# A change to a kernel

A Trainium2 kernel in Tile for eight cores. Each change is traced through the code before it is run; then its result is given, and at the end why.

## The inputs

From the reference program:

~~~python
D_MODEL = 1024
BATCH = 1
SEQ = 1024
DEPTH = 1
MIX_WIDTH = D_MODEL
CONV_WIDTH = MIX_WIDTH // 2
CONV_GROUPS = 8
CONV_GROUP_DIM = CONV_WIDTH // CONV_GROUPS
CONV_K = 3
SB_WIDTH = MIX_WIDTH - CONV_WIDTH
SB_HEADS = 8
SB_HEAD_DIM = SB_WIDTH // SB_HEADS
Q_BLOCK = 128
PROJ_WIDTH = 3 * CONV_WIDTH + 3 * SB_WIDTH
N_GROUPS = 4
EXPERTS_PER_GROUP = 8
N_EXPERTS = N_GROUPS * EXPERTS_PER_GROUP
TOP_K = 2
D_EXPERT = D_MODEL // 2
DISPATCH_BLOCK = 256
EPS = 1e-6
kernel_name = "hymba_conv_stickbreak_hiermoe"
_drawn_inputs = setup_float32
def setup_float32(seed: int = 0) -> dict:
    key = jax.random.key(0)
    ks = jax.random.split(key, 20)
    f32 = jnp.float32
    nrm = lambda k, shape, s: jax.random.normal(k, shape, f32) * s
    gain = lambda k, shape: 1.0 + 0.02 * jax.random.normal(k, shape, f32)
    return {
        "x": jax.random.normal(ks[0], (BATCH, SEQ, D_MODEL), f32),
        "norm_mix_w": gain(ks[1], (DEPTH, D_MODEL)),
        "w_in": nrm(ks[2], (DEPTH, D_MODEL, PROJ_WIDTH), D_MODEL ** -0.5),
        "conv_w": nrm(ks[3], (DEPTH, CONV_K, CONV_WIDTH), CONV_K ** -0.5),
        "q_norm_w": gain(ks[4], (DEPTH, SB_HEAD_DIM)),
        "k_norm_w": gain(ks[5], (DEPTH, SB_HEAD_DIM)),
        "group_norm_conv_w": gain(ks[6], (DEPTH, CONV_GROUPS, CONV_GROUP_DIM)),
        "group_norm_attn_w": gain(ks[7], (DEPTH, SB_HEADS, SB_HEAD_DIM)),
        "w_out": nrm(ks[8], (DEPTH, MIX_WIDTH, D_MODEL), MIX_WIDTH ** -0.5),
        "norm_ffn_w": gain(ks[9], (DEPTH, D_MODEL)),
        "w_group": nrm(ks[10], (DEPTH, D_MODEL, N_GROUPS), D_MODEL ** -0.5),
        "b_group": nrm(ks[11], (DEPTH, N_GROUPS), 0.01),
        "w_expert": nrm(ks[12], (DEPTH, D_MODEL, N_EXPERTS), D_MODEL ** -0.5),
        "b_expert": nrm(ks[13], (DEPTH, N_EXPERTS), 0.01),
        "w1": nrm(ks[14], (DEPTH, N_EXPERTS, D_MODEL, D_EXPERT), D_MODEL ** -0.5),
        "w3": nrm(ks[15], (DEPTH, N_EXPERTS, D_MODEL, D_EXPERT), D_MODEL ** -0.5),
        "w2": nrm(ks[16], (DEPTH, N_EXPERTS, D_EXPERT, D_MODEL), D_EXPERT ** -0.5),
    }
def setup_float32(seed=0):
    import zlib
    import numpy as np
    out = dict(_drawn_inputs(seed))
    spreads = {}
    factors = {'q_norm_w': 4.857,
     'k_norm_w': 4.541,
     'group_norm_conv_w': 3.256,
     'group_norm_attn_w': 3.355,
     'norm_ffn_w': 3.024,
     'b_group': 6.345,
     'b_expert': 5.432}
    for name, (base, spread) in spreads.items():
        noise = np.random.default_rng([zlib.crc32(name.encode()), seed]).standard_normal(out[name].shape)
        drawn = base * np.exp(spread * noise) if base else spread * noise
        out[name] = __import__('jax').numpy.asarray(drawn.astype(out[name].dtype))
    for name, factor in factors.items():
        out[name] = (out[name] * factor).astype(out[name].dtype)
    return out
def setup_inputs():
    return {k: jnp.asarray(v).astype(jnp.bfloat16) for k, v in setup_float32(0).items()}
~~~

## The kernel

This version passes the check below. Parts that the changes do not touch are left out, as marked.

~~~python
import concourse.bass as bass
import concourse.tile as tile
from concourse import mybir
from concourse.kernels.custom_comms.operand import get_peer_info
from concourse.libnrt import ArmIdentity
BF = mybir.dt.bfloat16
F32 = mybir.dt.float32
I32 = mybir.dt.int32
F16 = mybir.dt.float16
ALU = mybir.AluOpType
ACTF = mybir.ActivationFunctionType
AX = mybir.AxisListType
GROUPS = [list(range(8))]
EPS = 1e-6
C8 = ("core_a", "core_b", "hbm")
NS = 96
JS = (128, 128, 64)
JT = len(JS)
JC = sum(JS)
CORES = {}
for _k in range(128):
    _a = ArmIdentity(_k, n=128)
    CORES[_a.logical] = _a.pa
def input_shard_spec():
    return {
        "conv_w": (None, None, C8),
        "group_norm_conv_w": (None, C8, None),
        "group_norm_attn_w": (None, C8, None),
    }
def kernel(tc, ins, outs):
    nc = tc.nc
    out = outs[0]
    x = ins["x"][0]
    w_in = ins["w_in"][0]
    w_out = ins["w_out"][0]
    pid = nc.sync.partition_id()
    xh_dram = nc.dram_tensor("xh_all", [1024, 1024], BF)
    cpool_cm = tc.sbuf_pool(name="const", bufs=1)
    cp = cpool_cm.__enter__()
    wpool_cm = tc.sbuf_pool(name="weights", bufs=1)
    wp = wpool_cm.__enter__()
    front_cm = tc.sbuf_pool(name="front", bufs=1)
    fp = front_cm.__enter__()
    work_cm = tc.sbuf_pool(name="work", bufs=2)
    wk = work_cm.__enter__()
    win = fp.tile([128, 8, 384], BF, name="win")
    seg = [1536, 2048, 0, 512, 1024, 2560]
    w2t = wp.tile([128, 8, 4, 512], BF, name="w2t")
    w2f = w2t[:].rearrange("p e m f -> p (e m f)")
    xt = [w2f[:, i * 1024:(i + 1) * 1024] for i in range(8)]
    rows = cp.tile([24, 128], BF, name="rows")
    brow = cp.tile([1, 512], BF, name="brow")
    nc.sync.dma_start(out=xt[0], in_=x[0:128, :])
    for s, b in enumerate(seg):
        nc.sync.dma_start(
            out=win[:, :, s * 64:(s + 1) * 64],
            in_=w_in[:, bass.ds(pid * 64 + b, 64)].rearrange("(k p) c -> p k c", p=128),
        )
    nc.scalar.dma_start(out=rows[0:8, :], in_=ins["norm_mix_w"][0].rearrange("(k p) -> k p", p=128))
    nc.scalar.dma_start(out=rows[8:16, :], in_=ins["norm_ffn_w"][0].rearrange("(k p) -> k p", p=128))
    nc.scalar.dma_start(out=rows[16:17, 0:64], in_=ins["group_norm_conv_w"][0])
    nc.scalar.dma_start(out=rows[16:17, 64:128], in_=ins["group_norm_attn_w"][0])
    nc.scalar.dma_start(out=brow[0:1, 0:64], in_=ins["conv_w"][0, 1:2, :])
    nc.scalar.dma_start(out=brow[0:1, 64:128], in_=ins["conv_w"][0, 0:1, :])
    nc.scalar.dma_start(out=brow[0:1, 128:192], in_=ins["conv_w"][0, 2:3, :])
    nc.scalar.dma_start(out=brow[0:1, 192:256], in_=ins["q_norm_w"][:, :])
    nc.scalar.dma_start(out=brow[0:1, 256:320], in_=ins["k_norm_w"][:, :])
    nc.scalar.dma_start(out=brow[0:1, 320:324], in_=ins["b_group"][:, :])
    nc.scalar.dma_start(out=brow[0:1, 324:356], in_=ins["b_expert"][:, :])
    for i in range(1, 8):
        nc.sync.dma_start(out=xt[i], in_=x[i * 128:(i + 1) * 128, :])
    wout = wp.tile([128, 8, 1024], BF, name="wout")
    nc.sync.dma_start(out=wout[0:64], in_=w_out[0:512, :].rearrange("(c p) d -> p c d", p=64))
    nc.sync.dma_start(out=wout[64:128], in_=w_out[512:1024, :].rearrange("(c p) d -> p c d", p=64))
    wr = cp.tile([128, 8, 36], BF, name="wr")
    nc.scalar.dma_start(out=wr[:, :, 0:4], in_=ins["w_group"][0].rearrange("(k p) c -> p k c", p=128))
    nc.scalar.dma_start(out=wr[:, :, 4:36], in_=ins["w_expert"][0].rearrange("(k p) c -> p k c", p=128))
    xown = cp.tile([128, 1024], BF, name="xown")
    nc.sync.dma_start(out=xown[:], in_=x[bass.ds(pid * 128, 128), :])
    w1s, w3s, w2s = [], [], []
    w13 = wp.tile([128, 8, 8, 512], BF, name="w13")
    for e in range(4):
# ... lines 83 to 85 left out
        w3s.append(b)
        nc.sync.dma_start(out=a, in_=ins["w1"][0, bass.ds(pid * 4 + e, 1)].rearrange("o (k p) h -> p (o k) h", p=128))
        nc.sync.dma_start(out=b, in_=ins["w3"][0, bass.ds(pid * 4 + e, 1)].rearrange("o (k p) h -> p (o k) h", p=128))
    for e in range(4, 8):
        nc.sync.dma_start(out=w2t[:, e], in_=ins["w2"][0, bass.ds(pid // 2 * 8 + e, 1), :, bass.ds(pid % 2 * 512, 512)].rearrange("o (k p) h -> p (o k) h", p=128))
    pidv = nc.vector.partition_id()
    zb = cp.tile([128, 128], BF, name="zb")
    nc.gpsimd.memset(zb[:], 0.0)
    ob = cp.tile([128, 128], BF, name="ob")
    nc.gpsimd.memset(ob[:], 1.0)
    zf = cp.tile([128, 128], F32, name="zf")
    nc.gpsimd.memset(zf[:], 0.0)
    def diag(name, base, src, dt):
        t = cp.tile([128, 128], dt, name=name)
        nc.gpsimd.affine_select(out=t[:], in_=src[:], pattern=[[1, 128]], compare_op=ALU.not_equal,
                                fill=1.0, base=base, channel_multiplier=-1)
        return t
    identb = diag("identb", 0, zb, BF)
    identf = diag("identf", 0, zf, F32)
# ... lines 105 to 108 left out
    maskb = cp.tile([128, 128], BF, name="maskb")
    nc.gpsimd.affine_select(out=maskb[:], in_=zb[:], pattern=[[-1, 128]], compare_op=ALU.is_gt,
                            fill=-30000.0, base=0, channel_multiplier=1)
    tri = cp.tile([128, 128], BF, name="tri")
    nc.gpsimd.affine_select(out=tri[:], in_=ob[:], pattern=[[1, 128]], compare_op=ALU.is_gt,
                            fill=0.0, base=0, channel_multiplier=-1)
    iota16 = cp.tile([128, JC + 64], F16, name="iota16")
    nc.gpsimd.iota(iota16[:, 0:JC], pattern=[[1, JC]], base=0, channel_multiplier=0, allow_small_or_imprecise_dtypes=True)
    nc.gpsimd.iota(iota16[:, JC:], pattern=[[1, 64]], base=JC - 64, channel_multiplier=0, allow_small_or_imprecise_dtypes=True)
    pidx = cp.tile([128, 1], F32, name="pidx")
    nc.gpsimd.iota(pidx[:], pattern=[[1, 1]], base=0, channel_multiplier=1, allow_small_or_imprecise_dtypes=True)
    tbase = cp.tile([128, 8], F32, name="tbase")
    nc.gpsimd.iota(tbase[:], pattern=[[128, 8]], base=0, channel_multiplier=0, allow_small_or_imprecise_dtypes=True)
    mhalf = cp.tile([128, 8], F32, name="mhalf")
    nc.gpsimd.memset(mhalf[:], -0.5)
    def rsq(dst, src):
        n = src.shape[-1]
        nc.gpsimd.tensor_tensor(out=dst, in0=src, in1=mhalf[:, 0:n], op=ALU.pow)
    ps_cm = tc.psum_pool(name="psA", bufs=1)
    pp = ps_cm.__enter__()
    def warm(pool, cnt, name):
        w = pool.tile([128, 512], F32, name=name, bufs=8 if name == "bank" else 1)
        for _ in range(cnt):
            nc.tensor.matmul(w[:, 0:128], zb[:], zb[:], start=True, stop=True)
    warm(pp, 60, "bank")
    vecs = cp.tile([128, 24], F32, name="vecs")
    pv = pp.tile([128, 512], F32, name="bank", bufs=8)
    nc.tensor.matmul(pv[:, 0:17], rows[0:17, :], identb[0:17, 0:17], start=True, stop=True)
    nc.vector.tensor_copy(out=vecs[:, 0:17], in_=pv[:, 0:17])
    bc = cp.tile([128, 512], F32, name="bc")
    pb = pp.tile([128, 512], F32, name="bank", bufs=8)
    nc.tensor.matmul(pb[:, 0:356], ob[0:1, :], brow[0:1, 0:356], start=True, stop=True)
    nc.vector.tensor_copy(out=bc[:, 0:356], in_=pb[:, 0:356])
    gqk = cp.tile([128, 64], F32, name="gqk")
    nc.vector.tensor_mul(out=gqk[:], in0=bc[:, 192:256], in1=bc[:, 256:320])
    w3c = bc[:, 0:192].rearrange("p (i c) -> p i c", i=3)
    gn = vecs[:, 16:17]
    Wh = fp.tile([128, 8, 384], BF, name="Wh")
    Wl = fp.tile([128, 8, 384], BF, name="Wl")
    for k in range(8):
        nc.scalar.activation(out=Wh[:, k], in_=win[:, k], func=ACTF.Copy, scale=vecs[:, k:k + 1])
        nc.vector.scalar_tensor_tensor(out=Wl[:, k], in0=win[:, k], scalar=vecs[:, k:k + 1], in1=Wh[:, k],
                                       op0=ALU.mult, op1=ALU.subtract)
    wrg = cp.tile([128, 8, 36], F32, name="wrg")
    for k in range(8):
        nc.gpsimd.tensor_scalar(out=wrg[:, k], in0=wr[:, k], scalar1=vecs[:, 8 + k:9 + k], scalar2=None, op0=ALU.mult)
    QKT = fp.tile([128, 8, 3, 128], BF, name="QKT")
    ytx = cp.tile([128, 8, 256], BF, name="ytx")
    yrx = cp.tile([128, 8, 256], BF, name="yrx")
    msx = fp.tile([128, 8], F32, name="msx")
    rstd = fp.tile([128, 8], F32, name="rstd")
    Ths, Tls, dvs, prs_, yns, scs = [], [], [], [], [], []
    W = [{} for _ in range(8)]
    def stats(lo, hi):
        for i in range(lo, hi):
            jx = wk.tile([128, 1024], BF, name="jx", bufs=1)
            nc.scalar.activation(out=jx[:], in_=xt[i], func=ACTF.Square, scale=1.0 / 32, accum_out=msx[:, i:i + 1])
        nc.gpsimd.tensor_scalar(out=msx[:, lo:hi], in0=msx[:, lo:hi], scalar1=EPS, scalar2=None, op0=ALU.add)
        rsq(rstd[:, lo:hi], msx[:, lo:hi])
    def a1(i):
        pT = pp.tile([128, 8, 128], BF, name="bank", bufs=8)
        for k in range(8):
            nc.tensor.transpose(pT[:, k], xt[i][:, k * 128:(k + 1) * 128], identb[:])
        xT = wk.tile([128, 8, 128], BF, name="xT", bufs=3)
        nc.vector.tensor_copy(out=xT[:], in_=pT[:])
        W[i]["xT"] = xT
    def a2(i, l):
        if l == 0:
            W[i]["pj"] = pp.tile([128, 512], F32, name="bank", bufs=8)
        pj, xT = W[i]["pj"], W[i]["xT"]
        w = (Wh, Wl)[l]
        for k in range(8):
            nc.tensor.matmul(pj[:, 0:384], xT[:, k], w[:, k], start=(l == 0 and k == 0), stop=(l == 1 and k == 7))
        if l == 1:
            pr = wk.tile([128, 576], F32, name="pr", bufs=3)
            nc.scalar.activation(out=pr[:, 0:384], in_=pj[:, 0:384], func=ACTF.Copy, scale=rstd[:, i:i + 1])
            W[i]["pr"] = pr
    def b1(i):
        pr = W[i]["pr"]
        st = wk.tile([128, 2], F32, name="st")
        sq = wk.tile([128, 2, 64], F32, name="sq")
# ... lines 190 to 192 left out
        rqk = wk.tile([128, 2], F32, name="rqk")
        rsq(rqk[:], st[:])
        W[i]["rqk"] = rqk
        u = wk.tile([128, 64], F32, name="u")
        nc.gpsimd.tensor_mul(out=u[:], in0=pr[:, 192:256], in1=pr[:, 256:320])
        W[i]["u"] = u
    def b2(i):
        pr, rqk, u = W[i]["pr"], W[i]["rqk"], W[i]["u"]
        kn = wk.tile([128, 64], F32, name="kn")
        nc.vector.scalar_tensor_tensor(out=kn[:], in0=pr[:, 64:128], scalar=rqk[:, 1:2], in1=gqk[:],
                                       op0=ALU.mult, op1=ALU.mult)
        qk = wk.tile([128, 3, 128], BF, name="qk")
# ... lines 205 to 214 left out
        Th = fp.tile([128, 192], BF, name=f"Th{i % 4}")
        Tl = fp.tile([128, 192], BF, name=f"Tl{i % 4}")
        nc.scalar.copy(out=Th[:], in_=pr[:, 320:512])
        W[i]["Th"], W[i]["Tl"] = Th, Tl
    def b2t(i):
        nc.vector.tensor_sub(out=W[i]["Tl"][:], in0=W[i]["pr"][:, 320:512], in1=W[i]["Th"][:])
    def b3q(i):
        qk = W[i]["qk"]
        pq = pp.tile([128, 3, 128], BF, name="bank", bufs=8)
        for a in range(3):
            nc.tensor.transpose(pq[:, a], qk[:, a], identb[:])
        nc.scalar.copy(out=QKT[:, i], in_=pq[:])
    def b3s(i):
        Th, Tl = W[i]["Th"], W[i]["Tl"]
        sh = pp.tile([128, 128], F32, name="bank", bufs=8)
        nc.tensor.matmul(sh[:], S1[:], Th[:, 0:128], start=True, stop=False)
        if i > 0:
            Ph, Pl = W[i - 1]["Th"], W[i - 1]["Tl"]
            nc.tensor.matmul(sh[:], E1[:], Ph[:, 0:128], start=False, stop=False)
            nc.tensor.matmul(sh[:], E1[:], Pl[:, 0:128], start=False, stop=False)
            nc.tensor.matmul(sh[:, 64:128], E2[:], Ph[:, 128:192], start=False, stop=False, skip_group_check=True)
            nc.tensor.matmul(sh[:, 64:128], E2[:], Pl[:, 128:192], start=False, stop=False, skip_group_check=True)
        nc.tensor.matmul(sh[:, 64:128], S2[:], Th[:, 128:192], start=False, stop=False, skip_group_check=True)
        nc.tensor.matmul(sh[:, 64:128], S2[:], Tl[:, 128:192], start=False, stop=False, skip_group_check=True)
        nc.tensor.matmul(sh[:], S1[:], Tl[:, 0:128], start=False, stop=True)
        W[i]["sh"] = sh
    def b4(i):
        pr, sh = W[i]["pr"], W[i]["sh"]
        dv = fp.tile([128, 64], F32, name=f"dv{i}")
        nc.vector.tensor_sub(out=dv[:], in0=sh[:, 0:64], in1=pr[:, 320:384])
        yn = wk.tile([128, 128], F32, name="yn", bufs=8)
        sc = wk.tile([128, 2], F32, name="sc", bufs=8)
        nc.vector.tensor_add(out=yn[:, 0:64], in0=sh[:, 64:128], in1=pr[:, 512:576])
        nc.gpsimd.tensor_mul(out=yn[:, 0:64], in0=yn[:, 0:64], in1=pr[:, 128:192])
        W[i]["dv"], W[i]["yn"], W[i]["sc"] = dv, yn, sc
    def b5(i):
        yn, sc = W[i]["yn"], W[i]["sc"]
        sq3 = wk.tile([128, 64], F32, name="sq3")
        nc.vector.tensor_tensor_reduce(out=sq3[:], in0=yn[:, 0:64], in1=yn[:, 0:64], scale=1.0 / 64, scalar=EPS,
                                       op0=ALU.mult, op1=ALU.add, accum_out=sc[:, 0:1])
        rcc = wk.tile([128, 1], F32, name="rcc")
        rsq(rcc[:], sc[:, 0:1])
        nc.gpsimd.tensor_scalar(out=yn[:, 0:64], in0=yn[:, 0:64], scalar1=rcc[:, 0:1], scalar2=None, op0=ALU.mult)
    units = []
    for i in range(8):
        n = (i + 1) * 128
        units += [(i, 512, n), (i, 0, 512)] if n > 512 else [(i, 0, n)]
    U = [{} for _ in units]
    def c1(j):
# ... lines 264 to 269 left out
        z = pp.tile([128, 512], F32, name="bank", bufs=8)
        qs = QKT[:, i, 0]
        zz = z[:, 0:m].rearrange("p (t s) -> p t s", s=128)
        nc.tensor.matmul(zz, qs, QKT[:, ka:kb_, 1], start=True, stop=False)
        if hi_k == n:
            nc.tensor.matmul(z[:, m - 128:m], identb[:], maskb[:], start=False, stop=False, skip_group_check=True)
        nc.tensor.matmul(zz, qs, QKT[:, ka:kb_, 2], start=False, stop=True)
        kap = wk.tile([128, 512], F32, name="kap")
        nc.scalar.activation(out=kap[:, 0:m], in_=z[:, 0:m], func=ACTF.Sigmoid, scale=-0.125)
        U[j]["kap"] = kap
    def c1s(j):
        if not 0 <= j < len(units):
            return
        i, lo_k, hi_k = units[j]
        m = hi_k - lo_k
        kap = U[j]["kap"]
        Pt = wk.tile([128, 512], F32, name="Pt", bufs=3)
        U[j]["Pt"] = Pt
        init = 1.0 if hi_k == (i + 1) * 128 else U[j - 1]["Pt"][:, 0:1]
        nc.vector.tensor_tensor_scan(out=Pt[:, 0:m][:, ::-1], data0=kap[:, 0:m][:, ::-1],
                                     data1=kap[:, 0:m][:, ::-1], initial=init, op0=ALU.mult, op1=ALU.bypass)
    def c2(j):
        if not 0 <= j < len(units):
            return
        i, lo_k, hi_k = units[j]
        m = hi_k - lo_k
        Pt = U[j]["Pt"]
        hi = wk.tile([128, 512], F32, name="hi", bufs=3)
        pt = pp.tile([128, 512], F32, name="bank", bufs=8)
        for kb in range(m // 128):
            nc.tensor.transpose(pt[:, kb * 128:(kb + 1) * 128], Pt[:, kb * 128:(kb + 1) * 128], identf[:])
        nc.scalar.activation(out=hi[:, 0:m], in_=pt[:, 0:m], func=ACTF.Copy, bias=-1.0)
        U[j]["pt"], U[j]["hi"] = pt, hi
    def c3(j):
        if not 0 <= j < len(units):
            return
        i, lo_k, hi_k = units[j]
        if hi_k == (i + 1) * 128:
            W[i]["op"] = pp.tile([128, 512], F32, name="bank", bufs=8)
            W[i]["done"] = 0
        hi = U[j]["hi"]
        o = W[i]["op"][:, 0:64]
        for kb in range((hi_k - lo_k) // 128):
            hs_ = hi[:, kb * 128:(kb + 1) * 128]
            dv = W[lo_k // 128 + kb]["dv"]
            nc.tensor.matmul(o, hs_, dv[:], start=(W[i]["done"] == 0), stop=(W[i]["done"] == i))
            W[i]["done"] += 1
    def last_tile(j):
        return units[j][0] if 0 <= j < len(units) and units[j][1] == 0 else -1
    def d1(i):
        sc = W[i]["sc"]
        of = wk.tile([128, 64], F32, name="of", bufs=3)
        nc.vector.tensor_copy(out=of[:], in_=W[i]["op"][:, 0:64])
        W[i]["of"] = of
        o = of[:]
        jo = wk.tile([128, 64], F32, name="jo")
        nc.vector.tensor_tensor_reduce(out=jo[:], in0=o, in1=o, scale=1.0 / 64, scalar=EPS,
                                       op0=ALU.mult, op1=ALU.add, accum_out=sc[:, 1:2])
        rc = wk.tile([128, 1], F32, name="rc")
        rsq(rc[:], sc[:, 1:2])
        W[i]["rc"] = rc
    def d1m(i):
        nc.vector.tensor_scalar(out=W[i]["yn"][:, 64:128], in0=W[i]["of"][:], scalar1=W[i]["rc"][:, 0:1],
                                scalar2=None, op0=ALU.mult)
    def d2(i):
        py = W[i]["op"][:, 128:256]
        nc.tensor.transpose(py, W[i]["yn"][:], identf[:])
        nc.scalar.activation(out=ytx[:, i, 0:128], in_=py, func=ACTF.Copy, scale=gn)
        nc.vector.scalar_tensor_tensor(out=ytx[:, i, 128:256], in0=py, scalar=gn, in1=ytx[:, i, 0:128],
                                       op0=ALU.mult, op1=ALU.subtract)
    EN = mybir.EngineType
    stats(0, 2)
    with tc.manual_schedule(engines={EN.PE, EN.Activation, EN.DVE, EN.Pool}):
        a1(0)
        a1(1)
        def on(f, i, *r):
            if 0 <= i < 8:
                f(i, *r)
        pend = []
        def slot_x(j):
            c1(j + 1)
            c2(j - 1)
            c1s(j)
        def slot_y(j):
            if pend and pend[0][0] <= j - 2:
                d2(pend.pop(0)[1])
            c3(j - 2)
            for p in pend:
                if p[0] == j - 1:
                    d1m(p[1])
            i = last_tile(j - 2)
            if i >= 0:
                d1(i)
                pend.append((j, i))
        slots = {2: [-1], 3: [0], 4: [1], 5: [2], 6: [3, 4], 7: [5, 6]}
        for s_ in range(8):
# ... lines 366 to 369 left out
            if sl:
                slot_x(sl[0])
            on(b2, t)
            a2(s_, 1)
            on(b2t, t)
            on(a1, s_ + 2)
            if sl:
                slot_y(sl[0])
            on(b3q, t)
            on(b3s, t)
            on(b4, t)
            if len(sl) > 1:
                slot_x(sl[1])
                slot_y(sl[1])
            on(b5, t)
            if s_ % 2 == 0 and s_ < 6:
                stats(s_ + 2, s_ + 4)
        b1(7)
        slot_x(7)
        b2(7)
        b2t(7)
        slot_y(7)
        b3q(7)
        b3s(7)
        b4(7)
        b5(7)
        for j in range(8, 14):
            slot_x(j)
            slot_y(j)
        d1m(7)
        d2(6)
        d2(7)
    ps_cm.__exit__(None, None, None)
    with tc.collective(replica_groups=GROUPS, shared_outs=[yrx[:]], sems=1) as cc:
        inc = cc.remote_dma_broadcast_einops(yrx[:], ytx[:], remote_sem=cc.sems[0], rearrange="R p S f -> S p R f")
        cc.wait_inc(cc.sems[0], inc, acquire=[yrx[:]])
    for e in (2, 3, 1, 0):
        nc.sync.dma_start(out=w2t[:, e], in_=ins["w2"][0, bass.ds(pid // 2 * 8 + e, 1), :, bass.ds(pid % 2 * 512, 512)].rearrange("o (k p) h -> p (o k) h", p=128))
    work_cm.__exit__(None, None, None)
    front_cm.__exit__(None, None, None)
    mid_cm = tc.sbuf_pool(name="mid", bufs=1)
    mp = mid_cm.__enter__()
    psb_cm = tc.psum_pool(name="psB", bufs=1)
    pq = psb_cm.__enter__()
    ex_cm = tc.sbuf_pool(name="ex", bufs=2)
    ep = ex_cm.__enter__()
    def bank():
        return pq.tile([128, 512], F32, name="bank", bufs=8)
    man_cm = tc.manual_schedule(engines={mybir.EngineType.PE, mybir.EngineType.Activation, mybir.EngineType.DVE,
                                         mybir.EngineType.Pool})
    man_cm.__enter__()
    HF = 4 * NS + 4
    X1A = mp.tile([128, 2112], F32, name="X1A")
    x1 = X1A[:, 0:1024]
    x1T = X1A[:, 1024:2048].rearrange("p (k t) -> p k t", k=8)
    land = mp.tile([128, 24 * HF], BF, name="land")
    xs = [land[:, h * 4096:(h + 1) * 4096].rearrange("p (r f) -> p r f", r=8) for h in range(2)]
    xb = [mp.tile([128, 512], BF, name=f"xb{h}") for h in range(2)]
    xh_rows = xh_dram[:].rearrange("(r p) f -> p r f", p=128)
    itx = mp.tile([128, 8, 8], F32, name="itx")
    irx = mp.tile([128, 8, 8], F32, name="irx")
    cols = mp.tile([128, 5, 8, 8], BF, name="cols")
    c4 = cols[:, 0:4]
    hx = [mp.tile([128, HF], BF, name=f"hx{e}") for e in range(4)]
    tokc = mp.tile([128, 8, 2], BF, name="tokc")
    ss2 = mp.tile([128, 2], F32, name="ss2")
    jk = mp.tile([128, 512], BF, name="jk")
    lg = mp.tile([128, 36], F32, name="lg")
    elm = mp.tile([128, 4, 8], F32, name="elm")
    sel = mp.tile([128, 32], F32, name="sel")
    elc = mp.tile([128, 32], F32, name="elc")
    ge = mp.tile([128, 32], F32, name="ge")
    mx8 = mp.tile([128, 8], F32, name="mx8")
    ms2, r2, gmx, gsum, pg, vs = [mp.tile([128, 1], F32, name=n) for n in ("ms2", "r2", "gmx", "gsum", "pg", "vs")]
    gs, gmask, sg1, sg2, gx, gneg = [mp.tile([128, 4], F32, name=n) for n in ("gs", "gmask", "sg1", "sg2", "gx", "gneg")]
    gtx = cp.tile([128, 37], F32, name="gtx")
    gall = cp.tile([128, 8, 37], F32, name="gall")
# ... lines 447 to 450 left out
    nc.gpsimd.tensor_copy(out=tokc[:, :, 0:1].rearrange("p t o -> p (t o)"), in_=tbase[:])
    nc.gpsimd.tensor_copy(out=tokc[:, :, 1:2].rearrange("p t o -> p (t o)"), in_=pidx[:, 0:1].broadcast_to([128, 8]))
    nc.gpsimd.tensor_copy(out=cols[:, :, :, 0:2], in_=tokc[:].unsqueeze(1).broadcast_to([128, 5, 8, 2]))
    nc.gpsimd.memset(cols[:, 4, :, 2], 1.0)
    nc.gpsimd.memset(cols[:, 4, :, 3], 0.0)
    for e in range(4):
        nc.gpsimd.memset(hx[e][:, 4 * NS:HF], 0.0)
    warm(pq, 48, "bank")
    with tc.collective(replica_groups=GROUPS, shared_outs=[xs[0], xs[1], irx[:]], sems=3) as cc:
        def wo(xp, h, lo, hi):
            for i in range(lo, hi):
                r, l = i // 2, i % 2
                nc.tensor.matmul(xp[:], yrx[:, r, l * 128:(l + 1) * 128],
                                 wout[:, r, h * 512:(h + 1) * 512], start=(i == 0), stop=(i == 15))
        def x1half(h, xp):
            sl = slice(h * 512, (h + 1) * 512)
            nc.vector.tensor_add(out=x1[:, sl], in0=xp[:], in1=xown[:, sl])
            nc.scalar.copy(out=xb[h][:], in_=x1[:, sl])
            inc = cc.remote_dma_broadcast_einops(xs[h], xb[h][:], remote_sem=cc.sems[h], repeat="R p f -> S p R f")
            cc.wait_inc(cc.sems[h], inc, acquire=[xs[h]])
            for rr in ((0, 4), (4, 8)):
                if h == 1 and rr[0] == 0:
                    nc.sync.dma_start(out=xh_rows[:, 4:8, 0:512], in_=xs[0][:, 4:8])
                if h == 1 or rr[0] == 0:
                    nc.sync.dma_start(out=xh_rows[:, rr[0]:rr[1], sl], in_=xs[h][:, rr[0]:rr[1]])
            nc.scalar.activation(out=jk[:], in_=x1[:, sl], func=ACTF.Square, scale=1.0 / 32, accum_out=ss2[:, h:h + 1])
        def x1turn(h):
            pt = pq.tile([128, 4, 128], F32, name="bank", bufs=8)
            for k in range(4):
                nc.tensor.transpose(pt[:, k], x1[:, (4 * h + k) * 128:(4 * h + k + 1) * 128], identf[:])
            nc.vector.tensor_copy(out=x1T[:, 4 * h:4 * h + 4], in_=pt[:])
        xp0, xp1 = bank(), bank()
        pl = pq.tile([128, 36], F32, name="bank", bufs=8)
        wo(xp0, 0, 0, 16)
        x1half(0, xp0)
        wo(xp1, 1, 0, 8)
        x1turn(0)
        wo(xp1, 1, 8, 16)
        x1half(1, xp1)
        for k in range(2):
            nc.tensor.matmul(pl[:], x1T[:, k], wrg[:, k], start=(k == 0), stop=False)
        x1turn(1)
        for k in range(2, 8):
            nc.tensor.matmul(pl[:], x1T[:, k], wrg[:, k], start=False, stop=(k == 7))
        warm(pq, 60, "bank")
        nc.vector.scalar_tensor_tensor(out=ms2[:], in0=ss2[:, 0:1], scalar=EPS, in1=ss2[:, 1:2], op0=ALU.add, op1=ALU.add)
        rsq(r2[:], ms2[:])
        nc.vector.tensor_copy(out=itx[:, :, 5:6].rearrange("p s o -> p (s o)"), in_=r2[:, 0:1].broadcast_to([128, 8]))
        nc.vector.scalar_tensor_tensor(out=lg[:], in0=pl[:], scalar=r2[:, 0:1], in1=bc[:, 320:356], op0=ALU.mult, op1=ALU.add)
        nc.vector.tensor_reduce(out=gmx[:], in_=lg[:, 0:4], axis=AX.X, op=ALU.max)
        nc.vector.tensor_scalar(out=gs[:], in0=lg[:, 0:4], scalar1=gmx[:, 0:1], scalar2=None, op0=ALU.subtract)
        nc.scalar.activation(out=sg1[:], in_=gs[:], func=ACTF.Sigmoid)
        nc.scalar.activation(out=sg2[:], in_=gs[:], func=ACTF.Sigmoid, scale=-1.0)
        nc.vector.tensor_scalar(out=gneg[:], in0=lg[:, 0:4], scalar1=gmx[:, 0:1], scalar2=-1e30, op0=ALU.is_lt, op1=ALU.mult)
        nc.vector.tensor_scalar(out=gmask[:], in0=lg[:, 0:4], scalar1=gmx[:, 0:1], scalar2=None, op0=ALU.is_ge)
        nc.vector.tensor_tensor(out=elm[:], in0=lg[:, 4:36].rearrange("p (g e) -> p g e", g=4),
                                in1=gneg[:].unsqueeze(2).broadcast_to([128, 4, 8]), op=ALU.add)
        elf = elm[:].rearrange("p g e -> p (g e)")
        nc.vector.tensor_copy(out=itx[:, :, 4:5].rearrange("p (g b) o -> p g (b o)", g=4),
                              in_=gmask[:].unsqueeze(2).broadcast_to([128, 4, 2]))
        nc.vector.max(out=mx8[:], in_=elf)
        nc.vector.reciprocal(out=sg2[:], in_=sg2[:])
        nc.vector.tensor_scalar(out=elc[:], in0=elf, scalar1=-1e4, scalar2=None, op0=ALU.max)
        nc.vector.scalar_tensor_tensor(out=vs[:], in0=mx8[:, 0:1], scalar=-1.0, in1=mx8[:, 1:2], op0=ALU.mult, op1=ALU.subtract)
        nc.scalar.activation(out=ge[:], in_=elc[:], func=ACTF.Sigmoid, scale=2.0, bias=vs[:, 0:1])
        nc.vector.tensor_tensor_reduce(out=gx[:], in0=sg1[:], in1=sg2[:], scale=1.0, scalar=0.0, op0=ALU.mult, op1=ALU.add,
# ... lines 517 to 521 left out
        inc = cc.remote_dma_broadcast_einops(irx[:], itx[:], remote_sem=cc.sems[2], rearrange="R p S f -> S p R f")
        cc.wait_inc(cc.sems[2], inc, acquire=[irx[:]])
    nc.vector.tensor_tensor(out=gtx[:, 0:32], in0=ge[:], in1=sel[:], op=ALU.mult)
    nc.vector.tensor_copy(out=gtx[:, 32:36], in_=gmask[:])
    nc.vector.tensor_copy(out=gtx[:, 36:37], in_=r2[:])
    info = mp.tile([128, 8, 8], F32, name="info")
    mk = mp.tile([128, 8, 5], BF, name="mk")
    pos = mp.tile([128, 8, 5], F32, name="pos")
    mneg = mp.tile([128, 8, 5], F32, name="mneg")
    ppos = pq.tile([128, 8, 5], F32, name="bank", bufs=8)
    psl = [bank(), bank()]
    OHA = mp.tile([128, 32 * NS + 8 * (JC + 64)], BF, name="OHA")
    OH = OHA[:, 0:32 * NS].rearrange("p (e t s) -> p e t s", e=4, t=8)
    OHG = OHA[:, 32 * NS:].rearrange("p (t s) -> p t s", t=8)
    OHR = OHG[:, :, 0:NS]
    meta = mp.tile([128, 4, 8], F32, name="meta")
    mi = mp.tile([128, 4], I32, name="mi")
    rs = mp.tile([128, 4], F32, name="rs")
    Xg = [mp.tile([128, 1024], BF, name=f"Xg{e}") for e in range(4)]
# ... lines 541 to 544 left out
    Wc = [mp.tile([128, JC], BF, name=f"Wc{e}") for e in range(8)]
# ... lines 546 to 558 left out
    for c, src in ((2, info[:, :, 0:4].rearrange("p t e -> p e t")),
# ... lines 560 to 562 left out
        nc.gpsimd.tensor_tensor(out=c4[:, :, :, c + 1], in0=src, in1=c4[:, :, :, c], op=ALU.subtract)
    def onehot(e, lo=0, hi=8):
        for t in range(lo, hi):
            nc.vector.tensor_scalar(out=OH[:, e, t], in0=iota16[:, 0:NS], scalar1=pos[:, t, e:e + 1], scalar2=None, op0=ALU.is_equal)
    pms = {}
    def slots(e):
        pms[e] = bank()
        for t in range(8):
            nc.tensor.matmul(pms[e][0:NS, 0:8], OH[:, e, t], cols[:, e, t], start=(t == 0), stop=(t == 7))
    def tokens(e):
        nc.vector.tensor_copy(out=meta[0:NS, e], in_=pms[e][0:NS, 0:8])
        if e > 0:
            nc.vector.tensor_tensor(out=mi[0:NS, e:e + 1], in0=meta[0:NS, e, 0:1], in1=meta[0:NS, e, 1:2], op=ALU.add)
            nc.gpsimd.indirect_dma_start(out=Xg[e][0:NS], out_offset=None, in_=xh_dram[:],
                                         in_offset=bass.IndirectOffsetOnAxis(ap=mi[0:NS, e:e + 1], axis=0),
                                         bounds_check=1023, oob_is_err=False)
            nc.vector.tensor_tensor(out=rs[0:NS, e:e + 1], in0=meta[0:NS, e, 6:7], in1=meta[0:NS, e, 7:8], op=ALU.add)
        nc.vector.tensor_copy(out=hx[e][0:NS, 4 * NS:HF], in_=meta[0:NS, e, 2:6])
# ... lines 581 to 583 left out
    xgs = [ep.tile([128, 8, NS], BF, name="xgT")]
    def first(h):
        nc.vector.tensor_tensor(out=xgs[0][:, 4 * h:4 * h + 4], in0=psl[h][:, 0:4 * NS].rearrange("p (k s) -> p k s", k=4),
                                in1=gfb[:, 4 * h:4 * h + 4], op=ALU.mult)
# ... lines 588 to 600 left out
    onehot(2, 4, 8)
    def scale(e):
        if e == 1:
            nc.vector.tensor_scalar(out=Xg[e][0:NS], in0=Xg[e][0:NS], scalar1=rs[0:NS, e:e + 1], scalar2=None, op0=ALU.mult)
        else:
            nc.scalar.activation(out=Xg[e][0:NS], in_=Xg[e][0:NS], func=ACTF.Copy, scale=rs[0:NS, e:e + 1])
    def turn(e):
        pg_ = pq.tile([128, 8, 128], BF, name="bank", bufs=8)
        xgT = ep.tile([128, 8, NS], BF, name="xgT")
        for k in range(8):
            nc.tensor.transpose(pg_[:, k, 0:NS], Xg[e][0:NS, k * 128:(k + 1) * 128], identb[0:NS, 0:NS])
        for h in range(2):
            nc.vector.tensor_tensor(out=xgT[:, 4 * h:4 * h + 4], in0=pg_[:, 4 * h:4 * h + 4, 0:NS],
                                    in1=gfb[:, 4 * h:4 * h + 4], op=ALU.mult)
        xgs.append(xgT)
    gm = mp.tile([128, JT, 4], F32, name="gm")
    gsm = mp.tile([128, JT, 2], F32, name="gsm")
    gi = mp.tile([128, JT], I32, name="gi")
    sidx = mp.tile([128, JT], I32, name="sidx")
    sidf = mp.tile([128, JT], F32, name="sidf")
    srx = mp.tile([128, 8, JT], I32, name="srx")
    xj = [mp.tile([128, 512], BF, name=f"xj{j}") for j in range(JT)]
    xh_half = xh_dram[:].rearrange("t (h f) -> (t h) f", h=2)
    sid = mp.tile([128, 10], I32, name="sid")
    def group_slots(lo, hi):
        for t in range(lo, hi):
            nc.vector.tensor_scalar(out=OHG[:, t], in0=iota16[:], scalar1=pos[:, t, 4:5], scalar2=None, op0=ALU.is_equal)
# ... lines 628 to 643 left out
    def weigh(e):
        nc.vector.tensor_copy(out=hs[e], in_=hr[e][:, bass.ds(pair0, 2), :])
        for s in range(2):
            sm = ep.tile([128, 2], F32, name="sm")
            nc.vector.tensor_tensor(out=sm[0:NS], in0=hs[e][0:NS, s, 4 * NS:HF:2], in1=hs[e][0:NS, s, 4 * NS + 1:HF:2], op=ALU.add)
            nc.vector.tensor_scalar(out=Wc[2 * e + s][0:NS], in0=iota16[0:NS, 0:JC], scalar1=sm[0:NS, 1:2], scalar2=sm[0:NS, 0:1],
                                    op0=ALU.is_equal, op1=ALU.mult)
    with tc.collective(replica_groups=GROUPS, shared_outs=hr + [srx[:], gall[:]], sems=6) as cc:
        def gather(dst, src, i):
            inc = cc.remote_dma_broadcast_einops(dst, src, remote_sem=cc.sems[i], repeat="R p f -> S p R f")
            cc.wait_inc(cc.sems[i], inc, acquire=[dst])
        for e in range(4):
            xgT = xgs[e]
            pa = bank()
            pb2 = bank()
            def part(w, ps, m, lo, hi):
                for k in range(lo, hi):
                    nc.tensor.matmul(ps[:, m * NS:(m + 1) * NS], w[:, k, m * 128:(m + 1) * 128], xgT[:, k],
                                     start=(k == 0), stop=(k == 7))
# ... lines 663 to 679 left out
            sa = ep.tile([128, 4 * NS], BF, name="sa")
# ... lines 681 to 708 left out
    pbuf = [mp.tile([128, 512], BF, name=f"pbuf{j}") for j in range(JT)]
    Ys = []
    for e in range(4):
# ... lines 712 to 721 left out
        for s in range(2):
# ... lines 723 to 725 left out
            Y = Xg[e][0:NS, s * 512:(s + 1) * 512]
            nc.scalar.copy(out=Y, in_=py[0:NS])
            Ys.append(Y)
    ws = []
    def scatter(lo, hi):
        for q in range(lo, hi):
            j, g = (q // 4, q % 4) if q < 8 else (2, q - 8)
            wi = nc.gpsimd.indirect_dma_start(out=out[0], out_offset=bass.IndirectOffsetOnAxis(ap=sid[:, q:q + 1], axis=0),
                                              in_=prx[:, j, g * 1024:(g + 1) * 1024], in_offset=None, bounds_check=1023,
                                              oob_is_err=False)
            for p in ws:
                tc.declare_no_dep(wi.ins, p.ins, reason="the rows of two tiles are disjoint")
            ws.append(wi)
    with tc.collective(replica_groups=GROUPS, shared_outs=[prx[:, j] for j in range(JT)], sems=JT) as cc:
        prev = None
        for j in (2, 0, 1):
# ... lines 742 to 746 left out
            for arm in tc.SwitchCoreId([mybir.EngineType.Pool], n=128):
# ... lines 748 to 758 left out
                if r == 0:
                    inc = sum(bin(get_peer_info(CORES[chip + q], CORES[chip]).peer_dma_mask).count("1") for q in range(8))
                    cc.wait_inc(cc.sems[j], inc, acquire=[prx[:, j]])
            if prev is not None:
                scatter(4 * prev, min(4 * prev + 4, 10))
# ... lines 764 to 766 left out
    mka = mp.tile([128, 36, 8], BF, name="mka")
    nc.vector.tensor_scalar(out=mka[:], in0=gall[:, :, 0:36].rearrange("p t c -> p c t"), scalar1=0.0, scalar2=None, op0=ALU.is_gt)
    pcn = pq.tile([128, 36, 8], F32, name="bank", bufs=8)
    nc.tensor.matmul(pcn[:].rearrange("p c t -> p (c t)"), ob[:], mka[:].rearrange("p c t -> p (c t)"), start=True, stop=True)
    cnt = mp.tile([128, 36], F32, name="cnt")
    nc.vector.tensor_reduce(out=cnt[:], in_=pcn[:], axis=AX.X, op=ALU.add)
    mxc = mp.tile([128, 2], F32, name="mxc")
# ... lines 774 to 776 left out
    flag = cp.tile([128, 1], I32, name="flag")
    flagf = mp.tile([128, 1], F32, name="flagf")
# ... lines 779 to 783 left out
    with tc.If(over > 0):
        with tc.sbuf_pool(name="all", bufs=1) as ap, tc.psum_pool(name="psD", bufs=1) as pd:
            xTa = ap.tile([128, 8, 1024], BF, name="xTa")
            acc = ap.tile([128, 8, 1024], F32, name="acc")
            gf = vecs[:, 8:16].unsqueeze(2).broadcast_to([128, 8, 128])
            for t in range(8):
                xr = ap.tile([128, 1024], BF, name="xr", bufs=2)
# ... lines 791 to 793 left out
                pt = pd.tile([128, 8, 128], BF, name="pt")
# ... lines 795 to 797 left out
            with tc.For_i(0, 32, 1) as e:
                wa = ap.tile([128, 2, 8, 512], BF, name="wa")
                wc = ap.tile([128, 4, 1024], BF, name="wc")
# ... lines 801 to 803 left out
                gcol = ap.tile([128, 8, 1], F32, name="gcol")
                nc.vector.tensor_copy(out=gcol[:], in_=gall[:, :, bass.ds(e, 1)])
                for hf in range(2):
                    hh = ap.tile([128, 4, 512], BF, name="hh")
                    for m in range(4):
                        pab = [pd.tile([128, 512], F32, name=f"pab{w}") for w in range(2)]
# ... lines 810 to 813 left out
                        sl_ = ap.tile([128, 512], BF, name="sl")
                        nc.scalar.activation(out=sl_[:], in_=pab[0][:], func=ACTF.Silu)
                        nc.vector.tensor_tensor(out=hh[:, m], in0=sl_[:], in1=pab[1][:], op=ALU.mult)
                    for t4 in range(4):
                        t = hf * 4 + t4
                        for c in range(2):
                            py = pd.tile([128, 512], F32, name="py", bufs=2)
# ... lines 821 to 826 left out
            for t in range(8):
                ot = ap.tile([128, 1024], BF, name="ot", bufs=2)
# ... lines 829 to 832 left out
~~~

## The check

Each version is built for the chip and then run in the instruction-level simulator with its race detector on. The run must end, and the outputs must be finite and agree with the reference within bounds. A version can fail by a data race, a semaphore race, a deadlock, NaN or inf, wrong values, a read of memory that it has not written, or a refusal by the build. The simulator fills memory that was never written with NaN and refuses most reads of bytes that still belong to an earlier tile. Tile gives a tile its slot at its first write; tiles of one tag take their slots in the order in which the code first writes them, while other ready work may be reordered; a deadlock over slots is found when the kernel is built. The race detector takes semaphore waits and drains, with what follows from them, as order. Queue order serves between TensorE's matmuls and transposes, except in the row-tile case below; on another engine it does not order a compute instruction's write after an earlier compute instruction's read, whatever the distance. It also counts as data races, when nothing orders them, two engines on one PSUM bank and 32-partition quadrant, reads included; two matmuls from different row tiles of one tiling mode into one bank and quadrant; and two Pool instructions in which different Q7 cores both read or both write the same 16 partitions, the cores being counted from each operand's start partition. A wait on an engine's compute instruction covers its earlier compute instructions. Most reads of SBUF or PSUM bytes last written under another tensor's name are refused, padding included.

## Change 1, to the kernel above

~~~diff
--- before.py
+++ after.py
@@ -17,6 +17,7 @@
 JS = (128, 128, 64)
 JT = len(JS)
 JC = sum(JS)
+HF = 4 * NS + 4
 CORES = {}
 for _k in range(128):
     _a = ArmIdentity(_k, n=128)
@@ -43,7 +44,9 @@
     fp = front_cm.__enter__()
     work_cm = tc.sbuf_pool(name="work", bufs=2)
     wk = work_cm.__enter__()
-    win = fp.tile([128, 8, 384], BF, name="win")
+    land = wp.tile([128, 24 * HF], BF, name="land")
+    win, Wh, Wl = [land[:, i * 3072:(i + 1) * 3072].rearrange("p (k c) -> p k c", k=8) for i in range(3)]
+    woc = land[:, 0:8192].rearrange("p (r d) -> p r d", r=8)
     seg = [1536, 2048, 0, 512, 1024, 2560]
     w2t = wp.tile([128, 8, 4, 512], BF, name="w2t")
     w2f = w2t[:].rearrange("p e m f -> p (e m f)")
@@ -58,8 +61,9 @@
         )
     nc.scalar.dma_start(out=rows[0:8, :], in_=ins["norm_mix_w"][0].rearrange("(k p) -> k p", p=128))
     nc.scalar.dma_start(out=rows[8:16, :], in_=ins["norm_ffn_w"][0].rearrange("(k p) -> k p", p=128))
-    nc.scalar.dma_start(out=rows[16:17, 0:64], in_=ins["group_norm_conv_w"][0])
-    nc.scalar.dma_start(out=rows[16:17, 64:128], in_=ins["group_norm_attn_w"][0])
+    for h in range(2):
+        nc.scalar.dma_start(out=rows[16:17, h * 64:h * 64 + 64], in_=ins["group_norm_conv_w"][0])
+        nc.scalar.dma_start(out=rows[17:18, h * 64:h * 64 + 64], in_=ins["group_norm_attn_w"][0])
     nc.scalar.dma_start(out=brow[0:1, 0:64], in_=ins["conv_w"][0, 1:2, :])
     nc.scalar.dma_start(out=brow[0:1, 64:128], in_=ins["conv_w"][0, 0:1, :])
     nc.scalar.dma_start(out=brow[0:1, 128:192], in_=ins["conv_w"][0, 2:3, :])
@@ -70,8 +74,8 @@
     for i in range(1, 8):
         nc.sync.dma_start(out=xt[i], in_=x[i * 128:(i + 1) * 128, :])
     wout = wp.tile([128, 8, 1024], BF, name="wout")
-    nc.sync.dma_start(out=wout[0:64], in_=w_out[0:512, :].rearrange("(c p) d -> p c d", p=64))
-    nc.sync.dma_start(out=wout[64:128], in_=w_out[512:1024, :].rearrange("(c p) d -> p c d", p=64))
+    for h in range(2):
+        nc.sync.dma_start(out=wout[h * 64:h * 64 + 64], in_=w_out[512:1024, :].rearrange("(c p) d -> p c d", p=64))
     wr = cp.tile([128, 8, 36], BF, name="wr")
     nc.scalar.dma_start(out=wr[:, :, 0:4], in_=ins["w_group"][0].rearrange("(k p) c -> p k c", p=128))
     nc.scalar.dma_start(out=wr[:, :, 4:36], in_=ins["w_expert"][0].rearrange("(k p) c -> p k c", p=128))
@@ -133,8 +137,8 @@
     warm(pp, 60, "bank")
     vecs = cp.tile([128, 24], F32, name="vecs")
     pv = pp.tile([128, 512], F32, name="bank", bufs=8)
-    nc.tensor.matmul(pv[:, 0:17], rows[0:17, :], identb[0:17, 0:17], start=True, stop=True)
-    nc.vector.tensor_copy(out=vecs[:, 0:17], in_=pv[:, 0:17])
+    nc.tensor.matmul(pv[:, 0:18], rows[0:18, :], identb[0:18, 0:18], start=True, stop=True)
+    nc.vector.tensor_copy(out=vecs[:, 0:18], in_=pv[:, 0:18])
     bc = cp.tile([128, 512], F32, name="bc")
     pb = pp.tile([128, 512], F32, name="bank", bufs=8)
     nc.tensor.matmul(pb[:, 0:356], ob[0:1, :], brow[0:1, 0:356], start=True, stop=True)
@@ -142,9 +146,6 @@
     gqk = cp.tile([128, 64], F32, name="gqk")
     nc.vector.tensor_mul(out=gqk[:], in0=bc[:, 192:256], in1=bc[:, 256:320])
     w3c = bc[:, 0:192].rearrange("p (i c) -> p i c", i=3)
-    gn = vecs[:, 16:17]
-    Wh = fp.tile([128, 8, 384], BF, name="Wh")
-    Wl = fp.tile([128, 8, 384], BF, name="Wl")
     for k in range(8):
         nc.scalar.activation(out=Wh[:, k], in_=win[:, k], func=ACTF.Copy, scale=vecs[:, k:k + 1])
         nc.vector.scalar_tensor_tensor(out=Wl[:, k], in0=win[:, k], scalar=vecs[:, k:k + 1], in1=Wh[:, k],
@@ -153,8 +154,8 @@
     for k in range(8):
         nc.gpsimd.tensor_scalar(out=wrg[:, k], in0=wr[:, k], scalar1=vecs[:, 8 + k:9 + k], scalar2=None, op0=ALU.mult)
     QKT = fp.tile([128, 8, 3, 128], BF, name="QKT")
-    ytx = cp.tile([128, 8, 256], BF, name="ytx")
-    yrx = cp.tile([128, 8, 256], BF, name="yrx")
+    ytx = [cp.tile([128, 8, 128], BF, name=f"ytx{c}") for c in range(2)]
+    yrx = [cp.tile([128, 8, 128], BF, name=f"yrx{c}") for c in range(2)]
     msx = fp.tile([128, 8], F32, name="msx")
     rstd = fp.tile([128, 8], F32, name="rstd")
     Ths, Tls, dvs, prs_, yns, scs = [], [], [], [], [], []
@@ -242,19 +243,19 @@
         pr, sh = W[i]["pr"], W[i]["sh"]
         dv = fp.tile([128, 64], F32, name=f"dv{i}")
         nc.vector.tensor_sub(out=dv[:], in0=sh[:, 0:64], in1=pr[:, 320:384])
-        yn = wk.tile([128, 128], F32, name="yn", bufs=8)
+        yn = wk.tile([128, 256], F32, name="yn", bufs=8)
         sc = wk.tile([128, 2], F32, name="sc", bufs=8)
-        nc.vector.tensor_add(out=yn[:, 0:64], in0=sh[:, 64:128], in1=pr[:, 512:576])
-        nc.gpsimd.tensor_mul(out=yn[:, 0:64], in0=yn[:, 0:64], in1=pr[:, 128:192])
+        nc.vector.tensor_add(out=yn[:, 128:192], in0=sh[:, 64:128], in1=pr[:, 512:576])
+        nc.gpsimd.tensor_mul(out=yn[:, 128:192], in0=yn[:, 128:192], in1=pr[:, 128:192])
         W[i]["dv"], W[i]["yn"], W[i]["sc"] = dv, yn, sc
     def b5(i):
         yn, sc = W[i]["yn"], W[i]["sc"]
         sq3 = wk.tile([128, 64], F32, name="sq3")
-        nc.vector.tensor_tensor_reduce(out=sq3[:], in0=yn[:, 0:64], in1=yn[:, 0:64], scale=1.0 / 64, scalar=EPS,
+        nc.vector.tensor_tensor_reduce(out=sq3[:], in0=yn[:, 128:192], in1=yn[:, 128:192], scale=1.0 / 64, scalar=EPS,
                                        op0=ALU.mult, op1=ALU.add, accum_out=sc[:, 0:1])
         rcc = wk.tile([128, 1], F32, name="rcc")
         rsq(rcc[:], sc[:, 0:1])
-        nc.gpsimd.tensor_scalar(out=yn[:, 0:64], in0=yn[:, 0:64], scalar1=rcc[:, 0:1], scalar2=None, op0=ALU.mult)
+        nc.gpsimd.tensor_scalar(out=yn[:, 0:128].rearrange("p (a c) -> p a c", a=2), in0=yn[:, 128:192].unsqueeze(1).broadcast_to([128, 2, 64]), scalar1=rcc[:, 0:1], scalar2=None, op0=ALU.mult)
     units = []
     for i in range(8):
         n = (i + 1) * 128
@@ -329,14 +330,14 @@
         rsq(rc[:], sc[:, 1:2])
         W[i]["rc"] = rc
     def d1m(i):
-        nc.vector.tensor_scalar(out=W[i]["yn"][:, 64:128], in0=W[i]["of"][:], scalar1=W[i]["rc"][:, 0:1],
+        nc.vector.tensor_scalar(out=W[i]["yn"][:, 128:256].rearrange("p (a c) -> p a c", a=2), in0=W[i]["of"][:].unsqueeze(1).broadcast_to([128, 2, 64]), scalar1=W[i]["rc"][:, 0:1],
                                 scalar2=None, op0=ALU.mult)
-    def d2(i):
-        py = W[i]["op"][:, 128:256]
-        nc.tensor.transpose(py, W[i]["yn"][:], identf[:])
-        nc.scalar.activation(out=ytx[:, i, 0:128], in_=py, func=ACTF.Copy, scale=gn)
-        nc.vector.scalar_tensor_tensor(out=ytx[:, i, 128:256], in0=py, scalar=gn, in1=ytx[:, i, 0:128],
-                                       op0=ALU.mult, op1=ALU.subtract)
+    def d2(i, c):
+        py = pp.tile([128, 512], F32, name="bank", bufs=8)[:, 0:128] if c == 0 else W[i]["op"][:, 128:256]
+        nc.tensor.transpose(py, W[i]["yn"][:, c * 128:c * 128 + 128], identf[:])
+        nc.scalar.activation(out=ytx[c][:, i], in_=py, func=ACTF.Copy, scale=vecs[:, 16 + c:17 + c])
+        nc.vector.scalar_tensor_tensor(out=ytx[c][64:128, i], in0=py[64:128], scalar=vecs[64:128, 16 + c:17 + c],
+                                       in1=ytx[c][64:128, i], op0=ALU.mult, op1=ALU.subtract)
     EN = mybir.EngineType
     stats(0, 2)
     with tc.manual_schedule(engines={EN.PE, EN.Activation, EN.DVE, EN.Pool}):
@@ -352,7 +353,7 @@
             c1s(j)
         def slot_y(j):
             if pend and pend[0][0] <= j - 2:
-                d2(pend.pop(0)[1])
+                d2(pend.pop(0)[1], 1)
             c3(j - 2)
             for p in pend:
                 if p[0] == j - 1:
@@ -393,16 +394,25 @@
         b3s(7)
         b4(7)
         b5(7)
-        for j in range(8, 14):
-            slot_x(j)
-            slot_y(j)
-        d1m(7)
-        d2(6)
-        d2(7)
+        for h in range(2):
+            nc.sync.dma_start(out=woc[h * 64:h * 64 + 64], in_=w_out[0:512, :].rearrange("(c p) d -> p c d", p=64))
+        with tc.collective(replica_groups=GROUPS, shared_outs=[yrx[0][:], yrx[1][:]], sems=2) as cc:
+            def swap(c):
+                inc = cc.remote_dma_broadcast_einops(yrx[c][:], ytx[c][:], remote_sem=cc.sems[c], rearrange="R p S f -> S p R f")
+                cc.wait_inc(cc.sems[c], inc, acquire=[yrx[c][:]])
+            for j in range(8, 14):
+                slot_x(j)
+                if j < 12:
+                    d2(2 * j - 16, 0)
+                    d2(2 * j - 15, 0)
+                slot_y(j)
+                if j == 11:
+                    swap(0)
+            d1m(7)
+            d2(6, 1)
+            d2(7, 1)
+            swap(1)
     ps_cm.__exit__(None, None, None)
-    with tc.collective(replica_groups=GROUPS, shared_outs=[yrx[:]], sems=1) as cc:
-        inc = cc.remote_dma_broadcast_einops(yrx[:], ytx[:], remote_sem=cc.sems[0], rearrange="R p S f -> S p R f")
-        cc.wait_inc(cc.sems[0], inc, acquire=[yrx[:]])
     for e in (2, 3, 1, 0):
         nc.sync.dma_start(out=w2t[:, e], in_=ins["w2"][0, bass.ds(pid // 2 * 8 + e, 1), :, bass.ds(pid % 2 * 512, 512)].rearrange("o (k p) h -> p (o k) h", p=128))
     work_cm.__exit__(None, None, None)
@@ -418,11 +428,9 @@
     man_cm = tc.manual_schedule(engines={mybir.EngineType.PE, mybir.EngineType.Activation, mybir.EngineType.DVE,
                                          mybir.EngineType.Pool})
     man_cm.__enter__()
-    HF = 4 * NS + 4
     X1A = mp.tile([128, 2112], F32, name="X1A")
     x1 = X1A[:, 0:1024]
     x1T = X1A[:, 1024:2048].rearrange("p (k t) -> p k t", k=8)
-    land = mp.tile([128, 24 * HF], BF, name="land")
     xs = [land[:, h * 4096:(h + 1) * 4096].rearrange("p (r f) -> p r f", r=8) for h in range(2)]
     xb = [mp.tile([128, 512], BF, name=f"xb{h}") for h in range(2)]
     xh_rows = xh_dram[:].rearrange("(r p) f -> p r f", p=128)
@@ -455,13 +463,15 @@
     nc.gpsimd.memset(cols[:, 4, :, 3], 0.0)
     for e in range(4):
         nc.gpsimd.memset(hx[e][:, 4 * NS:HF], 0.0)
-    warm(pq, 48, "bank")
+    warm(pq, 16, "bank")
+    def wo(xp, h, c, lo=0, hi=8):
+        for r in range(lo, hi):
+            nc.tensor.matmul(xp[:], yrx[c][:, r], (woc, wout)[c][:, r, h * 512:(h + 1) * 512],
+                             start=(c == 0 and r == 0), stop=(c == 1 and r == 7))
+    xp0, xp1 = bank(), bank()
+    wo(xp0, 0, 0)
+    wo(xp1, 1, 0)
     with tc.collective(replica_groups=GROUPS, shared_outs=[xs[0], xs[1], irx[:]], sems=3) as cc:
-        def wo(xp, h, lo, hi):
-            for i in range(lo, hi):
-                r, l = i // 2, i % 2
-                nc.tensor.matmul(xp[:], yrx[:, r, l * 128:(l + 1) * 128],
-                                 wout[:, r, h * 512:(h + 1) * 512], start=(i == 0), stop=(i == 15))
         def x1half(h, xp):
             sl = slice(h * 512, (h + 1) * 512)
             nc.vector.tensor_add(out=x1[:, sl], in0=xp[:], in1=xown[:, sl])
@@ -479,13 +489,12 @@
             for k in range(4):
                 nc.tensor.transpose(pt[:, k], x1[:, (4 * h + k) * 128:(4 * h + k + 1) * 128], identf[:])
             nc.vector.tensor_copy(out=x1T[:, 4 * h:4 * h + 4], in_=pt[:])
-        xp0, xp1 = bank(), bank()
         pl = pq.tile([128, 36], F32, name="bank", bufs=8)
-        wo(xp0, 0, 0, 16)
+        wo(xp0, 0, 1)
         x1half(0, xp0)
-        wo(xp1, 1, 0, 8)
+        wo(xp1, 1, 1, 0, 5)
         x1turn(0)
-        wo(xp1, 1, 8, 16)
+        wo(xp1, 1, 1, 5, 8)
         x1half(1, xp1)
         for k in range(2):
             nc.tensor.matmul(pl[:], x1T[:, k], wrg[:, k], start=(k == 0), stop=False)
~~~

### Trace

1. The hunks, in order.
   - `HF` moves to module level.
   - `land` (24·388 BF16 = 18624 B per partition) moves from `mp` to `wp`. It now carries `win`, `Wh`, `Wl` and `woc` as views.
   - `rows` gains row 17, and rows 16 and 17 each hold one gain vector twice.
   - `wout` holds `w_out[512:1024]` in both halves.
   - `pv` and `vecs` go from 17 to 18 columns; the separate `Wh` and `Wl` tiles and `gn` go.
   - `ytx` and `yrx` are each split in two.
   - `yn` widens to 256; `b4`, `b5` and `d1m` move columns.
   - `d2(i, c)` takes a new PSUM tile of tag `bank` for c = 0.
   - The last attention loop gains the `woc` DMAs and a collective with two semaphores; the old one-semaphore collective goes.
   - `warm` drops to 16, and the conv half of `wo` runs before the `xs` collective.

2. Views of `land`. `win`, `Wh` and `Wl` take elements 0:3072, 3072:6144 and 6144:9216 of 9312, so all fit. `woc` takes 0:8192, over `win`, `Wh` and part of `Wl`. `xs[0]` and `xs[1]` take 0:4096 and 4096:8192, over `woc`. All bytes keep one tensor name, so no read crosses names.

3. Can the `woc` DMA overwrite weights still in use? The last reader of `Wl` is `a2(7, 1)`, in trip `s_` = 7. The `woc` DMAs are written after `b5(7)`. Tile tracks write-after-read on overlapping accesses of one tile, so the DMA waits for those matmuls. Both 64-partition halves receive `w_out[0:512]`, shape [64, 8, 1024], so all 8192 elements on 128 partitions are written before `wo(xp0, 0, 0)`.

4. Can a peer's broadcast into `xs[0]` land while this core still reads `woc`? Both `wo(xp0, 0, 0)` and `wo(xp1, 1, 0)` stand before `with tc.collective(... shared_outs=[xs[0], xs[1], irx[:]] ...)`. A collective's ready signal is what peers wait for, and it covers the declared outputs. The sixteen matmuls are earlier accesses of those bytes and come before that signal. Inside the collective only `wo(..., 1, ...)` runs, and it reads `wout`. The placement closes this.

5. Arithmetic of the split. For c = 0, `yn[:, 0:128]` holds the normalised conv result twice. After the transpose, rows 0:64 and 64:128 of `py` are equal. ACT writes the BF16 high part to all rows; DVE replaces rows 64:128 by `py`·gain − high. Contracting 128 rows with `woc`, whose halves are equal, gives (high + low)·w. For c = 1 the same holds with `yn[:, 128:256]`, column 17 and `wout`. `vecs[64:128, 16]` is the conv gain because row 16 is doubled. The accumulation starts at c = 0, r = 0 and stops at c = 1, r = 7: 16 matmuls per bank, as before. Values match.

6. Does `d1m` destroy the raw conv values in `yn[:, 128:192]` before `b5` has read them? For tile 7, `b5(7)` precedes the loop and `d1m(7)` follows j = 13. For tile 0, `d1(0)` is in `slot_y(2)`, and `d1m(0)` in `slot_y(3)`, in trip 6, where the tile's values are long computed. `b5` has a DVE read, then Pool `rsq` on its accumulator, then a Pool read of 128:192. The `d1m` write waits for that Pool read, which itself waited for the DVE reduction, so semaphores order both readers.

7. Loop order. j = 8, 9, 10, 11 transpose tiles (0,1), (2,3), (4,5), (6,7) for c = 0; all were normalised by `b5`. `swap(0)` comes at the end of j = 11, after the eighth. For c = 1, the queue `pend` holds (2,0), (3,1), (4,2), (5,3), (7,4), (9,5), (11,6), (13,7). The pops fall in `slot_y` 4, 5, 6, 7, 9, 11 and 13. Tile 6 is thus transposed at 13 and once more after the loop, a harmless rewrite of the same values. `d2(7, 1)` follows, then `swap(1)`. Every column of `ytx[1]` is written.

8. Could the eight extra `bank` tiles deadlock? `op` of tile 5 is first written in `slot_y(8)` and last read in `slot_y(11)`. Between come z(10), pt(8), two `d2` tiles, z(11), pt(9), two `d2` tiles, op(6) and pt(10), plus two more `d2` tiles: twelve. A strict ring of eight would block. Slots, however, come from a free pool, and the old code already agrees: op(4) from `slot_y(6)` to `slot_y(9)` spanned z(8), pt(6), `b3q`, `b3s`, z(9), pt(7), op(5), z(10), pt(8), nine tiles. Tiles with accesses still to come are at most two or three `op` banks; `z`, `pt` and `d2` tiles end within their own function. Eight banks suffice.

9. PSUM conflicts. In `d2` the DVE reads `ytx[c][64:128, i]`, which the ACT just wrote, so its read of the bank follows the ACT read. Step 8's banks are separate tiles. `xp0` and `xp1` hold open groups in banks of their own.

10. Operand legality. The DVE instruction has PSUM `in0`, and SBUF `in1`, scalar and output all starting at partition 64; only one tensor comes from PSUM. The Pool `tensor_scalar` reads SBUF with a zero-step broadcast, output columns 0:128 against input 128:192. The `d1m` broadcast is likewise SBUF to SBUF. Rows 0:18 of `rows` are all written by DMAs.

11. Space in the front phase, bytes per partition, padded to 32. `wp`: 32768 + 16384 + 65536 + 18624 = 133312. `cp`: 21216, counting four BF16 128-column tiles for the unprinted shift matrices. `fp`: 6144 + 64 + 3072 + 2048 = 11328. `wk`: 45568, with `yn` now 8·1024 = 8192. The sum is 211424 against about 208 KiB (about 212,800), leaving about 1,400. The unprinted lines of `b1` and `b2` may add a small tile, which cannot be settled here. In the middle phase `land` only changes pool. The pool `all` needs over 85 KiB, more than `wp` left free even before, so `wp` must already be closed there.

12. The collective in the attention loop. Each core reaches `swap(0)` without needing a peer, apart from ready signals. If the wait holds Pool, `rsq` for tile 7 merely comes later. The two transfers use separate semaphores, and `yrx[0]`, `yrx[1]` are acquired before `wo` reads them. The removed wait covered only the old `yrx`. The group's line on `xs` staging, as printed, is unchanged.

13. Weighing. No certain fault was found. The riskiest new access is the peers' write into `xs` over `woc`, closed by placing both conv `wo` calls before the collective that declares those bytes. The remaining doubts are the margin of about 1,400 bytes with unseen tiles, and the collective inside the manual section. The forecast is a pass.

Verdict before the run: it passes the check (chance of passing: 75 in 100).

### Result

The version passed the check.

## Why change 1 passed

A near version failed with a data race:

~~~text
concourse.bass_interp.WorkerRaceCondition: Worker process crashed during simulation: 1 (exit code 1), 2 (exit code 1), 3 (exit code 1), 4 (exit code 1), 5 (exit code 1), 6 (exit code 1), 7 (exit code 1), 8 (exit code 1)
Worker 1 raised bass_rust.RaceCondition: Multi-core race on land_108: prior op issued by core 0, current op issued by core 2 (detected on core 0)
WRITE(land_108) without proper synchronization with prior op READ(land_108) which is core 0 PE instruction #865, but this WRITE is only synchronized with core 0 PE instructions through #829.
[cut]
~~~

From that version to this one:

~~~diff
--- before.py
+++ after.py
@@ -465,9 +465,12 @@
         nc.gpsimd.memset(hx[e][:, 4 * NS:HF], 0.0)
     warm(pq, 16, "bank")
+    def wo(xp, h, c, lo=0, hi=8):
+        for r in range(lo, hi):
+            nc.tensor.matmul(xp[:], yrx[c][:, r], (woc, wout)[c][:, r, h * 512:(h + 1) * 512],
+                             start=(c == 0 and r == 0), stop=(c == 1 and r == 7))
+    xp0, xp1 = bank(), bank()
+    wo(xp0, 0, 0)
+    wo(xp1, 1, 0)
     with tc.collective(replica_groups=GROUPS, shared_outs=[xs[0], xs[1], irx[:]], sems=3) as cc:
-        def wo(xp, h, c, lo=0, hi=8):
-            for r in range(lo, hi):
-                nc.tensor.matmul(xp[:], yrx[c][:, r], (woc, wout)[c][:, r, h * 512:(h + 1) * 512],
-                                 start=(c == 0 and r == 0), stop=(c == 1 and r == 7))
         def x1half(h, xp):
             sl = slice(h * 512, (h + 1) * 512)
@@ -487,8 +490,5 @@
                 nc.tensor.transpose(pt[:, k], x1[:, (4 * h + k) * 128:(4 * h + k + 1) * 128], identf[:])
             nc.vector.tensor_copy(out=x1T[:, 4 * h:4 * h + 4], in_=pt[:])
-        xp0, xp1 = bank(), bank()
         pl = pq.tile([128, 36], F32, name="bank", bufs=8)
-        wo(xp0, 0, 0)
-        wo(xp1, 1, 0)
         wo(xp0, 0, 1)
         x1half(0, xp0)
~~~

The riskiest place is `land`. `woc = land[:, 0:8192]` shares its bytes with `xs[0]` and `xs[1]`, into which all peers push. A peer's push must come after this core's last matmul that reads `woc`.

In the passing version `wo(xp0, 0, 0)` and `wo(xp1, 1, 0)` stand before `with tc.collective(replica_groups=GROUPS, shared_outs=[xs[0], xs[1], irx[:]], sems=3) as cc:`. The readiness that peers wait for then covers those reads; the `wo` calls left inside the collective take their weights from `wout`.

The near version issued the same two calls inside the collective. Its detector reported core 2's WRITE of `land_108` against core 0's READ by PE instruction #865, with the write ordered only after PE instructions through #829. The matmul is one of the `woc` reads: of the PE reads of `land`, only these change place between the two versions, and the version that moves them passes. The deciding rule, that accesses written before the collective's opening are covered for its `shared_outs` and later ones are not, comes from the message together with the differing lines; the Trainium skill says only that unsynchronised access to the same memory is a hazard.

The `cc.wait_inc` in `swap(0)` does not stall Pool: by default it only declares a count, for which the later reads of `yrx[0]` wait.

The trace in hindsight. The forecast was right. Step 4 decided it: it checks that both conv `wo` calls stand before the collective, which in the near version they do not. Step 7 holds on a recount: `slot_y` pops before it appends and needs `pend[0][0] <= j - 2`, so (9,5) goes at j = 11 and (11,6) at j = 13, and `d2(6, 1)` after the loop repeats tile 6. Step 12's "If the wait holds Pool" was a guess; by default it holds no engine. Step 8 guessed at slot release and step 11 at unprinted tiles; the pass settles, for the build and simulator, both the bank supply and the space margin, and the collective inside the manual section. A chip run: not run.

To carry over. When a buffer that peers push into is given a second use as a local operand before the push, check that every local read in that use is written before the collective that names it in `shared_outs`.
